# A change to a kernel

A Trainium2 kernel in Tile. Each change is traced through the code before it is run; then its result is given, and at the end why.

## The inputs

From the reference program:

~~~python
D_MODEL = 1024
BATCH = 1
SEQ = 1024
DEPTH = 1
DEC_BATCH = 8
DEC_SEQ = 4
PAST_LEN = 4096
PAGE_SIZE = 128
ATTN_WIDTH = D_MODEL // 2
HEAD_DIM = 64
N_HEADS = ATTN_WIDTH // HEAD_DIM
N_KV_HEADS = 2
GROUP = N_HEADS // N_KV_HEADS
KV_WIDTH = N_KV_HEADS * HEAD_DIM
WINDOW = 128
POOL_WIDTH = D_MODEL - ATTN_WIDTH
POOL_WINDOWS = (2, 4, 8, 16)
N_POOL_GROUPS = len(POOL_WINDOWS)
POOL_GROUP_WIDTH = POOL_WIDTH // N_POOL_GROUPS
POOL_STATE = max(POOL_WINDOWS) - 1
IN_WIDTH = ATTN_WIDTH + 2 * KV_WIDTH + POOL_WIDTH
MIX_WIDTH = ATTN_WIDTH + POOL_WIDTH
D_FF = ((8 * D_MODEL + 3 * 256 - 1) // (3 * 256)) * 256
PLE_DIM = 256
EPS = 1e-6
kernel_name = "hymba_pool_swa_sink_decoder_step"
_drawn_inputs = setup_inputs
def setup_inputs(seed: int = 0) -> dict:
    key = jax.random.key(seed)
    ks = jax.random.split(key, 24)
    f32 = jnp.float32
    def nrm(k, shape, scale):
        return jax.random.normal(k, shape, f32) * scale
    def gain(k, shape):
        return 1.0 + 0.1 * jax.random.normal(k, shape, f32)
    return {
        "x_prompt": nrm(ks[0], (BATCH, SEQ, D_MODEL), 1.0),
        "x_sample": nrm(ks[1], (DEC_BATCH, DEC_SEQ, D_MODEL), 1.0),
        "p_prompt": nrm(ks[2], (DEPTH, BATCH, SEQ, PLE_DIM), 1.0),
        "p_sample": nrm(ks[3], (DEPTH, DEC_BATCH, DEC_SEQ, PLE_DIM), 1.0),
        "cache_k": nrm(ks[4], (DEPTH, DEC_BATCH, WINDOW, N_KV_HEADS, HEAD_DIM), 1.0),
        "cache_v": nrm(ks[5], (DEPTH, DEC_BATCH, WINDOW, N_KV_HEADS, HEAD_DIM), 1.0),
        "state_pool": nrm(ks[6], (DEPTH, DEC_BATCH, POOL_STATE, POOL_WIDTH), 1.0),
        "norm_mix_pre": gain(ks[7], (DEPTH, D_MODEL)),
        "norm_mix_post": gain(ks[8], (DEPTH, D_MODEL)),
        "norm_ffn_pre": gain(ks[9], (DEPTH, D_MODEL)),
        "norm_ffn_post": gain(ks[10], (DEPTH, D_MODEL)),
        "w_in": nrm(ks[11], (DEPTH, D_MODEL, IN_WIDTH), D_MODEL ** -0.5),
        "w_out": nrm(ks[12], (DEPTH, MIX_WIDTH, D_MODEL), MIX_WIDTH ** -0.5),
        "attn_sinks": nrm(ks[13], (DEPTH, N_HEADS), 0.5),
        "w_pool": nrm(ks[14], (DEPTH, N_POOL_GROUPS, POOL_GROUP_WIDTH, POOL_GROUP_WIDTH), POOL_GROUP_WIDTH ** -0.5),
        "pool_scale": gain(ks[15], (DEPTH, POOL_WIDTH)),
        "w_gate": nrm(ks[16], (DEPTH, D_MODEL, D_FF), D_MODEL ** -0.5),
        "w_up": nrm(ks[17], (DEPTH, D_MODEL, D_FF), D_MODEL ** -0.5),
        "w_down": nrm(ks[18], (DEPTH, D_FF, D_MODEL), D_FF ** -0.5),
        "w_ple": nrm(ks[19], (DEPTH, PLE_DIM, D_MODEL), PLE_DIM ** -0.5),
        "w_ple_gate": nrm(ks[20], (DEPTH, D_MODEL, D_MODEL), D_MODEL ** -0.5),
    }
def setup_inputs(seed=0):
    import zlib
    import numpy as np
    out = dict(_drawn_inputs(seed))
    spreads = {}
    factors = {'attn_sinks': 8.0}
    for name, (base, spread) in spreads.items():
        noise = np.random.default_rng([zlib.crc32(name.encode()), seed]).standard_normal(out[name].shape)
        drawn = base * np.exp(spread * noise) if base else spread * noise
        out[name] = __import__('jax').numpy.asarray(drawn.astype(out[name].dtype))
    for name, factor in factors.items():
        out[name] = (out[name] * factor).astype(out[name].dtype)
    return out
~~~

## The kernel

This version passes the check below. Parts that the changes do not touch are left out, as marked.

~~~python
from contextlib import ExitStack
import numpy as np
import concourse.bass as bass
import concourse.tile as tile
from concourse import mybir
from concourse._compat import with_exitstack
from concourse.masks import make_identity
F32 = mybir.dt.float32
F32R = mybir.dt.float32r
AF = mybir.ActivationFunctionType
ALU = mybir.AluOpType
AX = mybir.AxisListType
P = 128
D = 1024
KC = D // P
SEQ = 1024
NDEC, DSEQ = 8, 4
T = SEQ + NDEC * DSEQ
G = 3
N = T // G
NS = (N,) * G
OFF = tuple(N * g for g in range(G + 1))
NX = N
TB = 3
WIN = 128
NB = SEQ // WIN
PW = (2, 4, 8, 16)
PST = 15
FFC = 22
SLAB = 2
NSLAB = FFC // SLAB
AHEAD = 5
LOOK = 4
PLE = 256
EPS = 1e-6
NEG = -1.0e30
UPRE = 16
UEXT = PST + DSEQ
ULEN = UPRE + SEQ + NDEC * UEXT
W_PAIRS = 4
W_RAW = 3
WARM = 8
A_SLOTS = 28
# ... lines 44 to 75 left out
):
    nc = tc.nc
    te, ve, se, ge = nc.tensor, nc.vector, nc.scalar, nc.gpsimd
    cpool = ctx.enter_context(tc.tile_pool(name="cpool", bufs=1))
    wpool = ctx.enter_context(tc.tile_pool(name="wpool", bufs=1))
    apool = ctx.enter_context(tc.tile_pool(name="apool", bufs=1))
    spool = ctx.enter_context(tc.tile_pool(name="spool", bufs=2))
    psum = ctx.enter_context(tc.tile_pool(name="psum", bufs=8, space=bass.MemoryType.PSUM))
    dpool = ctx.enter_context(tc.tile_pool(name="dpool", bufs=1, space=bass.MemoryType.DRAM))
    cnt = [0]
    def nm(s):
        cnt[0] += 1
        return f"{s}{cnt[0]}"
    def act_tile(shape, dt=F32, s="a"):
        return apool.tile(shape, dt, tag="a", bufs=A_SLOTS, name=nm(s))
    def half(g, dt=F32, s="h"):
        return act_tile([P, 4, NS[g]], dt, s)
    pinned = [False]
    def mt(out, src):
        ins = te.transpose(out, src, ident)
        if pinned[0]:
            tc.keep_in_program_order(ins)
    def mm(*args, **kw):
        ins = te.matmul(*args, **kw)
        if pinned[0]:
            tc.keep_in_program_order(ins)
    def bank():
        return psum.tile([P, 512], F32, tag="b", name=nm("b"))
    def tmp(n, s="t", dt=F32):
        return spool.tile([P, n], dt, tag="tmp", bufs=5, name=nm(s), padded_shape=[P, NX])
    def kept(s):
        return spool.tile([P, N], F32, tag="hk", bufs=4, name=nm(s))
    def const(shape, src=None, s="c", dt=F32):
        t = cpool.tile(shape, dt, name=nm(s))
        if src is not None:
            nc.scalar.dma_start(t, src)
        return t
    gn = const([P, 4, KC], gains)
    psc, skp, skd = const([P, 4]), const([P, 8]), const([P, 2])
    ident = const([P, P])
    make_identity(nc, ident)
    ones = const([P, P])
    ge.memset(ones, 1.0)
    ones_r = const([P, P], dt=F32R)
    ge.tensor_copy(ones_r, ones)
    epst = const([P, 1])
    ge.memset(epst, EPS)
    plan = []
    fixed = [False]
    def fix(ins):
        if fixed[0]:
            tc.keep_in_program_order(ins)
    def split(hi, lo, src):
        fix(se.copy(hi, src))
        fix(ve.tensor_tensor(lo, src, hi.bitcast(F32), op=ALU.subtract))
    raws, pairs = {}, {}
    def w_load(j, home=None):
        if j >= len(plan) or j in raws:
            return
        src, shape = plan[j]
        t = home(shape) if home else wpool.tile(shape, F32, tag="wr", bufs=W_RAW, name=nm("wr"))
        nc.sync.dma_start(t, src)
        raws[j] = t
    def w_tile(shape, s):
        return wpool.tile(shape, F32R, tag="wp", bufs=2 * W_PAIRS, name=nm(s))
    def w_split(j, home=None):
        if j >= len(plan) or j in pairs:
            return
        w_load(j)
        shape = plan[j][1]
        hi, lo = (home(shape, F32R) if home else w_tile(shape, s) for s in ("wh", "wl"))
        split(hi, lo, raws[j])
        pairs[j] = (hi, lo)
    def weights(j, ahead=W_PAIRS - 1):
        for i in range(j, j + ahead + 1):
            w_split(i)
            w_load(i + 1)
        return pairs[j]
    def add_plan(src, shape):
        plan.append((src, shape))
        return len(plan) - 1
    U0 = [add_plan(w_in[6 + c], [P, KC, P]) for c in range(4)]
    WK = add_plan(w_in[0], [P, KC, P])
    WV = add_plan(w_in[1], [P, KC, P])
    WQ = [add_plan(w_in[2 + c], [P, KC, P]) for c in range(4)]
    WOP = [add_plan(w_out_a[1, j], [P, 4, 256]) for j in range(2)]
    WOA, WO = [], []
    for _ in range(2):
        WOA.append([add_plan(w_out_a[0, j], [P, 4, 256]) for j in range(2)])
        WO.append([None] * 4 + [add_plan(w_out_b[m], [P, KC, P]) for m in range(4)])
    FIRST2 = tuple(range(NSLAB - 2 * AHEAD, NSLAB, 2))
    WALK = [(s, (2,)) for s in FIRST2]
    WALK += [(s, (0, 1) if s in FIRST2 else (0, 1, 2)) for s in range(NSLAB)]
    LAST2 = len(WALK) - 1
    ITEMS = []
    def item(kind, *js):
        ITEMS.append((kind, js))
        return len(ITEMS) - 1
    def direct_item(src, shape):
        return item("direct", add_plan(src, shape))
    WGU, WD = [], []
    def down_at(n, i):
        if not n or 2 not in WALK[n - 1][1]:
            return ()
        if 2 in WALK[n][1]:
            return () if i else (0, 1)
        return (i,)
    for n, (s, gs) in enumerate(WALK):
# ... lines 184 to 198 left out
    SETS = [list(range(i, min(i + 2, NSLAB))) for i in range(0, NSLAB, 2)]
    QUARTER = {"P1": "11", "P2": "12", "P4": "22"}
    FIVE, TWO = ("P1", "P4", "P2", "S3", "S2"), ("S1", "S4")
    OPERAND = {"P1": "B11", "P2": "B21", "P4": "T4", "S2": "T2", "S3": "T3", "S1": "T1", "S4": "B22"}
    STEPS = [(k, (0, 1)) for k in FIVE + TWO]
    STEPS += [(k, at) for at in ((2, 3), (4, 5)) for k in FIVE]
    STEPS += [(k, (2, 3, 4, 5)) for k in TWO]
    SUMS_AT = ["P2", "P2"] + ["P4"] * 4
    WDN = {}
    for k, at in STEPS:
        for e in at:
            WDN[k, e] = item("quarter" if k in QUARTER else "dsum", k, e, at if e == at[-1] else ())
    WPE = [[], []]
    def plan_ple(n, m):
        wp = direct_item(w_ple[m // 4], [P, 2, 512]) if m % 4 == 0 else WPE[n][-1][0]
        WPE[n].append((wp, direct_item(w_pg[m], [P, KC, P])))
    for m in range(KC):
        plan_ple(0, m)
    PAIRS = ((1, 0), (3, 2), (5, 4), (7, 6))
    W1 = {a: WPE[0][a] if a == KC - 1 else None for a, _ in PAIRS}
    wp1 = WPE[0][-1][0]
    wp0 = None
    for a in (5, 3, 1):
        if a == 3:
            wp0 = item("home", add_plan(w_ple[0], [P, 2, 512]))
        W1[a] = (wp0 if a < 4 else wp1), direct_item(w_pg[a], [P, KC, P])
    RAW2 = {}
    for a, b in PAIRS:
        ja = ITEMS[W1[a][1]][1][0] if a == 1 else add_plan(w_pg[a], [P, KC, P])
        RAW2[a] = ja, add_plan(w_pg[b], [P, KC, P])
    HALF = {1: item("half", RAW2[1][1])}
    W2 = {}
    for a, _ in PAIRS:
        if a < KC - 1:
            HALF[a + 2] = item("half", RAW2[a + 2][1])
        W2[a] = HALF[a], item("sums", *RAW2[a])
    made = {}
    until = [len(ITEMS)]
    quarters = {}
    def q_load(q, e):
        if (q, e) not in quarters:
            n = len(SETS[e])
            shape = [P, n, 512]
            if q == "11" and e > 1:
                t = wpool.tile(shape, F32, tag="wr", bufs=W_RAW, name=nm("wq"))
            else:
                t = act_tile(shape, s="wq")
            s0 = SETS[e][0]
            row, col = int(q[1]) - 1, int(q[0]) - 1
            nc.sync.dma_start(t, w_dn[s0 : s0 + n, col, :, row, :].rearrange("s p n -> p s n"))
            quarters[q, e] = t
        return quarters[q, e]
    def q_loads(kind, js):
        for q in {"P1": ("11",), "P4": ("22", "21"), "P2": ("12",)}.get(js[0], ()):
            q_load(q, js[1])
    def q_split(t):
        hl = w_tile(t.shape, "qh"), w_tile(t.shape, "ql")
        split(*hl, t)
        return hl
    def q_sum(k, e):
        out, a, b, op = {
            "S1": ("22", "21", "22", ALU.add),
            "S3": ("21", "11", "21", ALU.subtract),
            "S2": ("11", "22", "11", ALU.subtract),
            "S4": ("12", "12", "11", ALU.subtract),
        }[k]
        for i in range(len(SETS[e])):
            ge.tensor_tensor(*(q_load(q, e)[:, i, :] for q in (out, a, b)), op=op)
    def need(k, ahead=LOOK):
        for i in range(len(made), max(k + 1, min(k + ahead + 1, until[0]))):
            kind, js = ITEMS[i]
            if kind in ("direct", "home"):
                w_split(js[0], act_tile if kind == "home" else None)
                made[i] = pairs[js[0]]
            elif kind == "half":
                w_load(js[0])
                t = w_tile([P, KC, P], "w2")
                made[i] = t[:, 0:4, :], t[:, 4:8, :]
                split(*made[i], raws[js[0]][:, 4:8, :])
            elif kind == "quarter":
                made[i] = q_split(q_load(QUARTER[js[0]], js[1]))
                if js[0] == SUMS_AT[js[1]]:
                    for n in ("S1", "S3", "S2"):
                        for e in js[2]:
                            q_sum(n, e)
                if js[0] == "P2":
                    for e in js[2]:
                        q_sum("S4", e)
            elif kind == "dsum":
                out = {"S1": "22", "S3": "21", "S2": "11", "S4": "12"}[js[0]]
                made[i] = q_split(q_load(out, js[1]))
            else:
                for j in js:
                    w_load(j)
                made[i] = w_sums(*(raws[j] for j in js))
            for kind, js in ITEMS[i + 1 : i + 3]:
                if kind not in ("quarter", "dsum"):
                    for j in js:
                        w_load(j)
            for kind, js in ITEMS[i + 1 : i + 7]:
                if kind in ("quarter", "dsum"):
                    q_loads(kind, js)
        return made[k]
    def gemm(ps, ops, start=True, stop=True, onto=False):
        last = len(ops) - 1
        kw = dict(skip_group_check=True) if onto else {}
        start = start and not onto
        for i, (wh, wl, xh, xl) in enumerate(ops):
            mm(ps, wh, xh, start=start and i == 0, stop=False, **kw)
            mm(ps, wh, xl, start=False, stop=False, **kw)
            mm(ps, wl, xh, start=False, stop=stop and i == last, **kw)
    def ops8(w, xs):
        wh, wl = w
        return [
            (wh[:, k, :], wl[:, k, :], xs[k // 4][0][:, k % 4, :], xs[k // 4][1][:, k % 4, :])
            for k in range(KC)
        ]
    ordered = [True]
    def order(ins):
        if ordered[0]:
            tc.keep_in_program_order(ins)
    def rstd_steps(acc, wait=14, even=False):
        n = acc.shape[1]
        at = (0, P, n - P)
        sm = bank()
        for i, lo in enumerate(at + at[2:] * even):
            mm(sm[:, i : i + 1], acc[:, lo : lo + P], ones[:, 0:1], start=True, stop=True)
        sd = spool.tile([P, TB], F32, tag="sd", name=nm("sd"))
        se.activation(sd, sm[:, :TB], AF.Sqrt, bias=epst, scale=1.0 / D)
        ve.reciprocal(sd, sd)
        hl = spool.tile([P, 2, TB], F32R, tag="hl", name=nm("hl"))
        ve.tensor_copy(hl[:, 0], sd)
        ve.tensor_tensor(hl[:, 1], sd, hl[:, 0].bitcast(F32), op=ALU.subtract)
        dg = spool.tile([P, 2, 3 * P], F32R, tag="dg", name=nm("dg"))[:, :, :n]
# ... lines 333 to 339 left out
        )
        dg2 = lambda: ve.tensor_tensor(
            dg[:, :, 2 * P :],
            ident[:, P - rest :].unsqueeze(1).to_broadcast([P, 2, rest]),
# ... lines 344 to 349 left out
        ps = bank()
        for h in range(2):
            mm(ps[:, :n], ones_r, dg[:, h], start=h == 0, stop=h == 1)
        return ps[:, :n]
    def acc_tile(g):
        return spool.tile([P, NS[g]], F32, tag=f"acc{g}", bufs=1, name=nm("acc"))
    def sum_halves(sqs, g):
        a, b = sqs
        add = ve.tensor_tensor(a, a, b, op=ALU.add)
        if g == 1:
            order(add)
        ve.tensor_tensor(a[:, 0:2, :], a[:, 0:2, :], a[:, 2:4, :], op=ALU.add)
        acc = acc_tile(g)
        ve.tensor_tensor(acc, a[:, 0, :], a[:, 1, :], op=ALU.add)
        return acc
    def bc4(r):
        return r.unsqueeze(1).to_broadcast([P, 4, r.shape[1]])
    def load(dst, src, by=None):
        tc.keep_in_program_order((by or nc.sync).dma_start(dst, src))
    warm = bank()
    for _ in range(WARM):
        te.matmul(warm[:, :P], ones, ones, start=True, stop=True)
    xr = {}
    def x_load(g, h, parts=(4,)):
        xr[g, h] = half(g, s="xr")
        c = 0
        for n in parts:
            load(xr[g, h][:, c : c + n, :], x[:, 4 * h + c : 4 * h + c + n, OFF[g] : OFF[g + 1]])
            c += n
    xs, acc1, r1 = [[None] * 2 for _ in range(G)], [None] * G, [None] * G
    def x_operand(g, h, behind=False, cs=range(4)):
        t = xr[g, h]
        hi, lo = xs[g][h] = xs[g][h] or (half(g, F32R), half(g, F32R))
        for c in cs:
            gc = gn[:, 0, 4 * h + c : 4 * h + c + 1]
            fix(se.activation(hi[:, c, :], t[:, c, :], AF.Identity, scale=gc))
            ins = ve.scalar_tensor_tensor(
                lo[:, c, :], t[:, c, :], gc, hi[:, c, :].bitcast(F32), op0=ALU.mult, op1=ALU.subtract
            )
            (order if behind else fix)(ins)
    def x_squares(g):
        sqs = [xr[g, h] for h in range(2)]
        for t in sqs:
            fix(se.activation(t, t, AF.Square))
        acc1[g] = sum_halves(sqs, g)
    def u_load(c, h, by=None):
        j = U0[c]
        if h == 0:
            shape = plan[j][1]
            raws[j] = act_tile(shape) if c == 3 else wpool.tile(shape, F32, tag="wr", bufs=W_RAW, name=nm("wr"))
        load(raws[j][:, 4 * h : 4 * h + 4, :], plan[j][0][:, 4 * h : 4 * h + 4, :], by)
    def u_split(c, h):
        j = U0[c]
        if h == 0:
            pairs[j] = w_tile(plan[j][1], "wh"), w_tile(plan[j][1], "wl")
        split(*(t[:, 4 * h : 4 * h + 4, :] for t in pairs[j]), raws[j][:, 4 * h : 4 * h + 4, :])
    u_load(0, 0, nc.scalar)
    tc.keep_in_program_order(se.activation(const([P, 1]), epst, AF.Sqrt))
    x_load(0, 0, (1, 1, 2))
    for c in range(1, 4):
        u_load(c, 0)
    x_load(0, 1)
    for c in range(2):
        u_load(c, 1)
    x_load(1, 0)
    for c in range(2, 4):
        u_load(c, 1)
    x_load(1, 1)
    fixed[0] = True
    x_operand(0, 0, cs=range(1))
    u_split(0, 0)
    x_operand(0, 0, cs=range(1, 4))
    for c in range(1, 4):
        u_split(c, 0)
    x_operand(0, 1)
    for c in range(2):
        u_split(c, 1)
    x_load(2, 0)
    x_operand(1, 0)
    for c in range(2, 4):
        u_split(c, 1)
    x_squares(0)
    fixed[0] = False
    x_operand(1, 1)
    x_load(2, 1)
    for dst, src in ((psc, pscale), (skp, sink_p), (skd, sink_d)):
        load(dst, src)
    wpl = wpool.tile([P, 4, P], F32, tag="wr", bufs=W_RAW, name="wpl")
    nc.sync.dma_start(wpl, w_pool)
    mixp, mixa = [None] * G, [None] * G
    def mix_tiles(g):
        return half(g, F32R, "mh"), half(g, F32R, "ml")
# ... lines 442 to 450 left out
    def toks(a, g):
        lo, hi = UPRE + OFF[g], UPRE + min(SEQ, OFF[g + 1])
        parts = [(a[:, lo:hi], slice(0, hi - lo))]
        if hi - lo < NS[g]:
            d = a[:, UPRE + SEQ : ULEN].rearrange("p (b t) -> p b t", t=UEXT)
            parts.append((d[:, :, PST:], slice(hi - lo, NS[g])))
        return parts
    def like(a, v):
        return a.rearrange("p (b t) -> p b t", t=DSEQ) if len(v.shape) == 3 else a
# ... lines 460 to 464 left out
    def u_decode(c):
        return us[c][:, UPRE + SEQ : ULEN].rearrange("p (b t) -> p b t", t=UEXT)
    def u_prod(c, g, h):
        if h == 0:
            ups[c, g] = bank()
        ps = ups[c, g][:, : NS[g]]
        wh, wl = pairs[U0[c]]
        xh, xl = xs[g][h]
        for k in range(4):
            mm(ps, wh[:, 4 * h + k, :], xh[:, k, :], start=h == 0 and k == 0, stop=False)
            mm(ps, wh[:, 4 * h + k, :], xl[:, k, :], start=False, stop=False)
        for k in range(4):
            mm(ps, wl[:, 4 * h + k, :], xh[:, k, :], start=False, stop=h == 1 and k == 3)
    def u_evict(c, g):
        for v, cols in toks(us[c], g):
            ve.tensor_tensor(v, like(ups[c, g][:, cols], v), like(r1[g][:, cols], v), op=ALU.mult)
    def u_norm(steps, g):
        try:
            next(steps)
        except StopIteration as e:
            se.copy(acc1[g], e.value)
            r1[g] = acc1[g]
# ... lines 487 to 494 left out
    x_operand(2, 0, behind=True)
# ... lines 496 to 547 left out
    def u_mix(c):
        for g in range(G):
            ps = bank()
            hi, lo = mixp[g][0][:, c, :], mixp[g][1][:, c, :]
            gemm(ps[:, : NS[g]], [(wplh[:, c, :], wpll[:, c, :], hi, lo)])
            gc = psc[:, c : c + 1]
            se.activation(hi, ps[:, : NS[g]], AF.Identity, scale=gc)
            ve.scalar_tensor_tensor(lo, ps[:, : NS[g]], gc, hi.bitcast(F32), op0=ALU.mult, op1=ALU.subtract)
# ... lines 556 to 562 left out
        dst = qkv[i]
# ... lines 564 to 575 left out
    QS = P + DSEQ
# ... lines 577 to 603 left out
        at = lo_tok
# ... lines 605 to 615 left out
    def softmax(t, nh, scale, sk, nsk):
        mx = spool.tile([P, nh], F32, tag="mx", name=nm("mx"))
        ve.tensor_reduce(mx, t, axis=AX.X, op=ALU.max)
        nmx = spool.tile([P, nh], F32, tag="nmx", name=nm("nmx"))
        ve.scalar_tensor_tensor(nmx, mx, -scale, nsk, op0=ALU.mult, op1=ALU.min)
        es = spool.tile([P, nh], F32, tag="es", name=nm("es"))
        ve.tensor_tensor(es, sk, nmx, op=ALU.add)
        se.activation(es, es, AF.Exp)
        sm = spool.tile([P, nh], F32, tag="sm", name=nm("sm"))
# ... lines 625 to 628 left out
        ve.tensor_tensor(sm, sm, es, op=ALU.add)
# ... lines 630 to 632 left out
    def m4(i, n=4):
        return am[:, i, :].unsqueeze(1).to_broadcast([P, n, WIN])
    def v4(a):
        return a.rearrange("p (c k) -> p c k", k=WIN)
# ... lines 637 to 639 left out
        first = (b - w + 1) * WIN
# ... lines 641 to 666 left out
    def turned(b, t):
# ... lines 668 to 679 left out
        return ptx, pty
    def values(b, parts):
        ptx, pty = parts
        heads = [(slice(64 * kv, 64 * kv + 64), slice(4 * kv, 4 * kv + 4)) for kv in range(2)]
        if not b:
            o = bank()
            for cols, hs in heads:
                mm(o[cols, :], vtok[:, b, cols], ptx[:, hs, :], start=True, stop=True)
            put(o, 0, WIN)
            return
        os2 = [bank() for _ in range(2)]
        halves = [slice(0, 64), slice(64, P)]
        for cols, hs in heads:
            for o, qs in zip(os2, halves):
                mm(o[cols, :256], vmix[:, b, cols], ptx[:, hs, qs], start=True, stop=False)
        for kv, (cols, hs) in enumerate(heads):
            for i in range(2):
                lo = (i + kv) % 2
                qs = halves[lo]
                mm(os2[lo][cols, :256], vtok[qs, b - 1 + lo, cols], pty[qs, hs, qs], start=False, stop=True)
        for o, qs in zip(os2, halves):
            put(o, b * WIN + qs.start, 64)
    ckt = act_tile([P, NDEC, WIN])
    cvt = act_tile([P, NDEC, P])
    NK = WIN + NDEC * DSEQ
# ... lines 705 to 708 left out
    def dscores():
        t = act_tile([P, 2, NK])
        kvs = [(kv, slice(64 * kv, 64 * kv + 64), bank()) for kv in range(2)]
        for b in range(NDEC):
            for _, rows, ps in kvs:
                mm(ps[:, :WIN], qm[rows, b * P : (b + 1) * P], ckt[rows, b, :], start=b == 0, stop=b == NDEC - 1)
        for _, rows, ps in kvs:
            mm(ps[:, WIN:NK], qd[rows], kT[rows, SEQ:], start=True, stop=True)
        for kv, _, ps in kvs:
            ve.tensor_tensor(t[:, kv, :], ps[:, :NK], dmt[:, kv, :], op=ALU.add)
        softmax(t, 2, 0.125, skd, nskd)
        return t
    def dturned(t):
        pt = act_tile([P, 4, P])
        ps = bank()
        for kv in range(2):
            mt(ps[:, kv * P : (kv + 1) * P], t[:, kv, :WIN])
            mt(ps[: NDEC * DSEQ, (2 + kv) * P : (3 + kv) * P], t[:, kv, WIN:])
        two = ps.rearrange("p (k r) -> p k r", r=P)
        ve.tensor_copy(pt[:, 0:2, :], two[:, 0:2, :])
        ve.tensor_copy(pt[: NDEC * DSEQ, 2:4, :], two[: NDEC * DSEQ, 2:4, :])
        return pt
    def dvalues(pt, o):
# ... lines 732 to 735 left out
        for b in range(NDEC):
            for kv, cols in enumerate(heads):
                mm(
                    by_b(o[cols, :P])[:, :, b, :],
                    cvt[:, b, cols],
                    by_b(pt[:, kv, :])[:, :, b, :],
                    start=False,
                    stop=b == NDEC - 1,
                )
    def out_pool(m, g):
        wh, wl = weights(WOP[m // 2], 1)
        cols = slice((m % 2) * P, (m % 2 + 1) * P)
        ps = bank()
        hi, lo = mixp[g]
        gemm(ps[:, : NS[g]], [(wh[:, k, cols], wl[:, k, cols], hi[:, k, :], lo[:, k, :]) for k in range(4)])
        se.copy(ys[g][0][:, m, :], ps[:, : NS[g]])
    acc = [acc_tile(g) for g in range(G)]
    def squares_into(acc_g, src, first, pin=lambda ins: ins):
        if first:
            pin(se.activation(acc_g, src, AF.Square))
        else:
            sq = tmp(src.shape[-1], "sq")
            pin(se.activation(sq, src, AF.Square))
            pin(ve.tensor_tensor(acc_g, acc_g, sq, op=ALU.add))
    def out_attn(m, g):
        wh, wl = weights(WOA[g != 2][m // 2], 1)
        cols = slice((m % 2) * P, (m % 2 + 1) * P)
        ps = bank()
        hi, lo = mixa[g]
        gemm(ps[:, : NS[g]], [(wh[:, k, cols], wl[:, k, cols], hi[:, k, :], lo[:, k, :]) for k in range(4)])
        yv = ys[g][0][:, m, :]
        ve.tensor_tensor(yv, yv, ps[:, : NS[g]], op=ALU.add)
        squares_into(acc[g], yv, m == 0)
        se.activation(yv, yv, AF.Identity, scale=gn[:, 1, m : m + 1])
    def out_proj(m, g):
        w = weights(WO[g != 2][m], 0)
        ps = bank()
        if ys[g][1] is None:
            ys[g][1] = half(g, s="y")
        gemm(ps[:, : NS[g]], ops8(w, [mixa[g], mixp[g]]))
        se.activation(ys[g][1][:, m - 4, :], ps[:, : NS[g]], AF.Identity, scale=gn[:, 1, m : m + 1])
        squares_into(acc[g], ps[:, : NS[g]], False)
    fill = [(out_pool, m, g) for m in range(4) for g in (2, 0, 1)]
    fill += [(out_attn, m, 2) for m in range(4)] + [(out_proj, m, 2) for m in range(4, KC)]
    def filler(n):
        for _ in range(n):
            if fill:
                f, *at = fill.pop(0)
                f(*at)
# ... lines 785 to 801 left out
        parts = turned(a, t)
# ... lines 803 to 818 left out
    x1d = [[dpool.tile([P, 4, NS[g]], F32, name=nm("x1d")) for _ in range(2)] for g in range(G)]
# ... lines 820 to 823 left out
    def turn(n):
        now[0] += n
        for ch in [ch for ch in chains if ch[2]] or list(chains):
            while ch in chains and ch[1] <= now[0]:
                try:
                    load, wait = next(ch[0])
                except StopIteration:
                    chains.remove(ch)
                    break
                dve[0] = max(dve[0], now[0]) + load / share[0]
                ch[1] = dve[0] + wait
    def chain(steps, wait=0, alone=False):
        chains.append([steps, now[0] + wait, alone])
    def finish(ch_list):
        for ch in ch_list:
            for _ in ch[0]:
                pass
            chains.remove(ch)
# ... lines 842 to 874 left out
    def f_operand(src, g):
        hi, lo = half(g, F32R, "fh"), half(g, F32R, "fl")
        split(hi, lo, src)
        return hi, lo
    f7 = {}
    def t_sum(name):
        (b11, b21), (b12, b22) = ys[0], ys[1]
        out, a, b = {
            "T1": (b11, b12, b11),
            "T3": (b12, b22, b12),
            "T2": (b22, b22, b11),
            "T4": (b21, b21, b22),
        }[name]
        ve.tensor_tensor(out, a, b, op=ALU.subtract)
        f7[name] = f_operand(out, 0)
    pinned[0] = True
    chain(ffn_steps(2), 16, alone=True)
# ... lines 892 to 910 left out
    spilled = {}
    def hid_put(slot, ht):
        split(new_hid[0][:, slot, :], new_hid[0][:, SLAB + slot, :], ht)
    def stage(key, pair, src):
        e = next(i for i, ps in enumerate(SETS) if pair in ps)
        i = SETS[e].index(pair)
        if (key, e) not in staged:
            staged[key, e] = act_tile([P, 2, 2, N], F32R, "st")
        t = staged[key, e]
        split(t[:, 0, i, :], t[:, 1, i, :], src)
        if i == len(SETS[e]) - 1:
            spilled[key, e] = dpool.tile([P, 2, 2, N], F32, name=nm("xd"))
            if e < len(SETS) - 1:
                spill(key, e)
    def spill(key, e):
        n = len(SETS[e])
        nc.sync.dma_start(spilled[key, e][:, :, :n], staged[key, e][:, :, :n].bitcast(F32))
    evens = []
    def pair_put(pair, slot, h0, h1):
        def sub(out, a, b):
            ve.tensor_tensor(out, a, b, op=ALU.subtract)
        if slot == 0:
            stage("B11", pair, h0)
            sub(h0, h1, h0)
            stage("T1", pair, h0)
            evens[:] = h0, h1
            return
        t1, b12 = evens
        stage("B21", pair, h0)
        stage("B22", pair, h1)
        sub(t1, h1, t1)
        stage("T2", pair, t1)
        sub(h0, h0, t1)
        stage("T4", pair, h0)
        sub(b12, h1, b12)
        stage("T3", pair, b12)
    def w_sums(a1, a2):
        a11, a12, a21, a22 = a1[:, 0:4, :], a1[:, 4:8, :], a2[:, 0:4, :], a2[:, 4:8, :]
# ... lines 949 to 956 left out
        for src in (a1, a2):
            hl = w_tile([P, KC, P], "sh"), w_tile([P, KC, P], "sl")
            split(*hl, src)
            two.append(hl)
        (s24, s31) = two
        return {"S2": quarter(s24, 0), "S4": quarter(s24, 1), "S3": quarter(s31, 0), "S1": quarter(s31, 1)}
    def ops4(w, x):
        return [(w[0][:, k, :], w[1][:, k, :], x[0][:, k, :], x[1][:, k, :]) for k in range(4)]
    def quarter(w, h):
        return tuple(t[:, 4 * h : 4 * h + 4, :] for t in w)
    SUMS = [p[2] for ps in WGU for p in ps if p[2] is not None]
    until[0] = SUMS[0]
    def gate_up(items, pair, slot, gs, pending):
        ig, iu, is_ = items
        n = N
        def product(w, x, onto=None):
            ps = bank() if onto is None else onto
            gemm(ps[:, :n], ops4(w, x), onto=onto is not None)
            turn(12)
            return ps
        def direct(w):
            ps = bank()
            gemm(ps[:, :n], ops8(w, fs[2]))
            turn(24)
            return ps[:, :n]
        def add(out, a, ps):
            ve.tensor_tensor(out, a, ps[:, :n], op=ALU.add)
        wg = need(ig)
        if 0 in gs:
            p1 = tmp(n, "p1")
            ps1 = product(quarter(wg, 0), f7["B11"])
            se.copy(p1, ps1[:, :n])
            until[0] = next((a for a in SUMS if a > is_), len(ITEMS))
        if 2 in gs:
            sl = tmp(n, "sl")
            se.activation(sl, direct(wg), AF.Silu)
        elif 0 in gs:
            p4 = product(quarter(need(iu), 1), f7["T4"])
        if 0 in gs:
            c11 = tmp(n, "c11")
            se.activation(c11, product(quarter(wg, 1), f7["B21"], ps1)[:, :n], AF.Silu)
            pending()
        wu = need(iu)
        if 2 in gs:
            ve.tensor_tensor(sl, sl, direct(wu), op=ALU.mult)
            if slot == 0:
                new_hid[0] = half(2, F32R, "hid")
            hid_put(slot, sl)
        if 0 not in gs:
            pending()
            return
        if 2 in gs:
            p4 = product(quarter(wu, 1), f7["T4"])
        s = need(is_)
        add(p1, p1, product(s["S2"], f7["T2"]))
        u3 = kept("u3")
        add(u3, p1, product(s["S3"], f7["T3"]))
        c21 = kept("c21")
        add(c21, u3, p4)
        ve.tensor_tensor(c21, c21, c11, op=ALU.mult)
        p5 = product(s["S1"], f7["T1"])
        add(u3, u3, p5)
        add(p1, p1, p5)
        add(p1, p1, product(s["S4"], f7["B22"]))
        se.activation(p1, p1, AF.Silu)
        ve.tensor_tensor(u3, u3, p1, op=ALU.mult)
        pair_put(pair, slot, c21, u3)
    os_ = [None] * G
    def down(n, m):
        wh, wl = need(WD[n][m // 4])
        cols = slice((m % 4) * P, (m % 4 + 1) * P)
        ps = bank()
        v = ps[:, : NS[2]]
        h = hid[0]
        gemm(v, [(wh[:, k, cols], wl[:, k, cols], h[:, k, :], h[:, SLAB + k, :]) for k in range(SLAB)])
        turn(6)
        if os_[2] is None:
            os_[2] = [half(2, s="o") for h in range(2)]
        o = os_[2][m // 4][:, m % 4, :]
        if m not in begun:
            begun.add(m)
            se.copy(o, v)
        else:
            ve.tensor_tensor(o, o, v, op=ALU.add)
    begun = set()
    x2 = [[None] * 2 for _ in range(G)]
    x2s = [None] * G
    pls = [None] * G
    acc3 = [None] * G
    def finished(m, g, *pin):
        first = acc3[g] is None
        if first:
            acc3[g] = acc_tile(g)
        o = os_[g][m // 4][:, m % 4, :]
        squares_into(acc3[g], o, first, *pin)
        se.activation(o, o, AF.Identity, scale=gn[:, 3, m : m + 1])
    sums7 = {}
    xops = {}
    def x_get(n):
        if n < len(STEPS):
            k, at = STEPS[n]
            for e in at:
                key = OPERAND[k]
                if (key, e) not in xops:
                    w = len(SETS[e])
                    t = act_tile([P, 2, 2, N], F32R, "xo")
                    nc.sync.dma_start(t[:, :, :w].bitcast(F32), spilled[key, e][:, :, :w])
                    xops[key, e] = t
    def down7(n):
        k, at = STEPS[n]
        final = n >= len(STEPS) - len(FIVE + TWO)
        for i in range(n, n + 2):
            x_get(i)
        if k not in sums7:
            sums7[k] = half(0, s="u")
            if len(sums7) == len(FIVE + TWO):
                os_[0] = [sums7["P2"], sums7["P4"]]
                os_[1] = [sums7["P1"], sums7["S3"]]
        banks = [bank() for _ in range(4)] if len(at) > 2 else [None] * 4
        def part(j, e):
            wh, wl = need(WDN[k, e], 2)
            x = xops[OPERAND[k], e]
            cols = slice(j * P, (j + 1) * P)
            ops = [(wh[:, i, cols], wl[:, i, cols], x[:, 0, i, :], x[:, 1, i, :]) for i in range(len(SETS[e]))]
            gemm(banks[j][:, :N], ops, e == at[0], e == at[-1])
            turn(3 * len(ops))
        if len(at) > 2:
            for e in at[:-1]:
                for j in range(4):
                    part(j, e)
        for j in range(4):
            if len(at) > 2:
                part(j, at[-1])
            else:
                banks[j] = bank()
                for e in at:
                    part(j, e)
            v = banks[j][:, :N]
            u = {q: t[:, j, :] for q, t in sums7.items()}
            def add(out, a, b):
                ve.tensor_tensor(out, a, b, op=ALU.add)
            if n < len(FIVE + TWO):
                se.copy(u[k], v)
                continue
            add(u[k], u[k], v)
            if not final:
                continue
            if k == "P2":
                add(u["P2"], u["P1"], u["P2"])
                finished(j, 0)
            elif k == "S2":
                add(u["P1"], u["P1"], u["S2"])
                add(u["S3"], u["S3"], u["P1"])
                add(u["P4"], u["P4"], u["S3"])
                finished(4 + j, 0)
            elif k == "S1":
                add(u["S3"], u["S3"], u["S1"])
                add(u["P1"], u["P1"], u["S1"])
                finished(4 + j, 1)
            elif k == "S4":
                add(u["P1"], u["P1"], u["S4"])
                finished(j, 1)
    e7 = {}
    def e_sum(name):
        (b11, b21), (b12, b22) = x2[0], x2[1]
        (t1, t3), (t2, t4) = os_[0], os_[1]
        out, a, b = {
            "T1": (t1, b12, b11),
            "T3": (t3, b22, b12),
            "T2": (t2, b22, t1),
            "T4": (t4, b21, t2),
        }[name]
        ve.tensor_tensor(out, a, b, op=ALU.subtract)
        e7[name] = f_operand(out, 0)
    def ple_steps(g):
        pl = half(g, F32R, "pl")
        pls[g] = pl[:, 0:2, :], pl[:, 2:4, :]
        for k in range(2):
            pr = tmp(NS[g], "pr")
            nc.sync.dma_start(pr, p[:, k, OFF[g] : OFF[g + 1]])
            split(pl[:, k, :], pl[:, 2 + k, :], pr)
        x2s[g] = []
        for h in range(2):
            x2[g][h] = half(g, s="x2")
            nc.sync.dma_start(x2[g][h], x1d[g][h])
        r = yield from rstd_steps(acc3[g], 28)
        for h in range(2):
            yh, xh = os_[g][h], x2[g][h]
            ve.tensor_tensor(yh, yh, bc4(r), op=ALU.mult)
            ve.tensor_tensor(xh, xh, yh, op=ALU.add)
            yield 20, 0
            if g == 2:
                x2s[g].append(f_operand(xh, g))
            elif (g, h) != (1, 0):
                e7[f"B{h + 1}{g + 1}"] = f_operand(xh, g)
            yield 10, 0
        if g == 1:
            for name in ("T1", "T2", "T3", "T4"):
                e_sum(name)
                yield 20, 0
    def downs(n, halves):
        hid[:] = old_hid
        for h in halves:
            for m in range(4 * h, 4 * h + 4):
                down(n, m)
    for n, (s, gs) in enumerate(WALK):
        if n == AHEAD:
            finish(list(chains))
        old_hid = list(new_hid)
        for i in range(SLAB):
            if n == len(WALK) - 1:
                x_get(i)
            gate_up(WGU[n][i], s, i, gs, lambda: downs(n - 1, down_at(n, i)))
    old_hid = list(new_hid)
    downs(LAST2, (0, 1))
    for k in OPERAND.values():
        spill(k, len(SETS) - 1)
    share[0] = 0.3
    for n in range(len(STEPS) - 2):
        down7(n)
        for m in {3: range(3), 4: range(3, KC)}.get(n, ()):
            finished(m, 2, tc.keep_in_program_order)
        if n == 4:
            chain(ple_steps(2), 30)
    finish(list(chains))
    early = {}
    def embed(wp, m, g):
        ph, pl = pls[g]
        wh, wl = need(wp)
        cols = slice((m % 4) * P, (m % 4 + 1) * P)
        pp = bank()
        gemm(pp[:, :N], [(wh[:, k, cols], wl[:, k, cols], ph[:, k, :], pl[:, k, :]) for k in range(2)])
        turn(6)
        return pp[:, :N]
    def embed_early(wp, m, g, tiles=[None, None]):
        if m % 4 == 0:
            tiles[m // 4] = half(g, s="pp")
        v = tiles[m // 4][:, m % 4, :]
        se.copy(v, embed(wp, m, g))
        early[m, g] = v
    def ple_end(gate, wp, m, g, parts=1, into=None):
        pp = early.pop((m, g)) if (m, g) in early else embed(wp, m, g)
        xm = x2[g][m // 4][:, m % 4, :]
# ... lines 1200 to 1211 left out
    def ple_out(m, g):
        wp, w = WPE[0][m]
        need(wp)
        pg = bank()
        gemm(pg[:, :N], ops8(need(w), x2s[g]))
        turn(24)
        ple_end(pg[:, :N], wp, m, g)
    def product(w, x):
        ps = bank()
        gemm(ps[:, :N], ops4(w, x))
        turn(12)
        return ps[:, :N]
    p1s = []
    def ple_first(a):
        wp, w = W1[a]
        need(wp)
        wg = need(w)
        if not p1s:
            p1s.append(half(0, s="p1"))
        ps = bank()
        gemm(ps[:, :N], ops4(quarter(wg, 0), e7["B11"]))
        turn(12)
        se.copy(p1s[0][:, a // 2, :], ps[:, :N])
        yield
        gemm(ps[:, :N], ops4(quarter(wg, 1), e7["B21"]), onto=True)
        turn(12)
        ple_end(ps[:, :N], wp, a, 0)
    def ple_rest(a, b):
        w, js = W2[a]
        p1 = p1s[0][:, a // 2, :]
        def add(out, x, ps):
            ve.tensor_tensor(out, x, ps, op=ALU.add)
        a22 = need(w)
        p4 = product(a22, e7["T4"])
        s = need(js)
        add(p1, p1, product(s["S2"], e7["T2"]))
        early_s4 = b < KC - 2
        if early_s4:
            s4 = product(s["S4"], e7["B22"])
        u3 = tmp(N, "u3")
        add(u3, p1, product(s["S3"], e7["T3"]))
        if early_s4:
            add(p1, p1, s4)
        c21 = tmp(N, "c21")
        add(c21, u3, p4)
        ple_end(c21, None, b, 0)
        p5 = product(s["S1"], e7["T1"])
        add(u3, u3, p5)
        add(p1, p1, p5)
        ple_end(u3, None, b, 1)
        if early_s4:
            ple_end(p1, None, a, 1)
        else:
            ple_end(product(s["S4"], e7["B22"]), None, a, 1, parts=2, into=p1)
    chain(ple_steps(0), 84)
    down7(len(STEPS) - 2)
    down7(len(STEPS) - 1)
    share[0] = 0.7
    chain(ple_steps(1), 56)
    for m in range(KC):
        ple_out(m, 2)
        embed_early(WPE[0][m][0], m, 0)
    finish(chains[:-1])
    until[0] = W2[1][1]
    firsts = [ple_first(a) for a in (7, 5, 3, 1)]
    def embeds(wp, ms):
        for m in ms:
            embed_early(wp, m, 1)
    next(firsts[0])
    next(firsts[1])
    list(firsts[0])
    embeds(W1[7][0], range(4, KC))
    next(firsts[2])
    list(firsts[1])
    next(firsts[3])
    list(firsts[2])
    until[0] = len(ITEMS)
    for a, _ in PAIRS[1:]:
        for j in RAW2[a]:
            w_load(j, act_tile if j != RAW2[3][1] else None)
    embeds(W1[1][0], range(4))
    list(firsts[3])
    finish(list(chains))
    for a, b in PAIRS:
        ple_rest(a, b)
_OUTS = [
    ("y", (P, KC, T)),
    ("kp", (P, WIN)),
    ("vp", (P, P)),
# ... lines 1301 to 1314 left out
    tiles = lambda w: w.reshape(w.shape[0] // P, P, w.shape[1] // P, P).transpose(2, 1, 0, 3)
# ... lines 1316 to 1334 left out
        "w_pg": tiles(i["w_ple_gate"][0]),
# ... lines 1336 to 1348 left out
def kernel(**inputs):
# ... lines 1350 to 1353 left out
    for name, a in _layout(inputs).items():
        arrays[f"in_{name}_dram"] = a
        args.append(nc.dram_tensor(f"in_{name}_dram", a.shape, mybir.dt.from_np(a.dtype), kind="ExternalInput").ap())
    for name, shape in _OUTS:
        args.append(nc.dram_tensor(f"out_{name}_dram", shape, F32, kind="ExternalOutput").ap())
# ... lines 1359 to 1375 left out
~~~

## The check

Each version is built for the chip and then run in the instruction-level simulator with its race detector on. The run must end, and the outputs must be finite and agree with the reference within bounds. A version can fail by a data race, a semaphore race, a deadlock, NaN or inf, wrong values, a read of memory that it has not written, or a refusal by the build. The simulator fills memory that was never written with NaN and refuses most reads of bytes that still belong to an earlier tile. Tile gives a tile its slot at its first write; tiles of one tag take their slots in the order in which the code first writes them, while other ready work may be reordered; a deadlock over slots is found when the kernel is built.

## Change 1, to the kernel above

~~~diff
--- before.py
+++ after.py
@@ -214,7 +214,7 @@
         WPE[n].append((wp, direct_item(w_pg[m], [P, KC, P])))
     for m in range(KC):
         plan_ple(0, m)
-    PAIRS = ((1, 0), (3, 2), (5, 4), (7, 6))
+    PAIRS = ((7, 6), (1, 0), (3, 2), (5, 4))
     W1 = {a: WPE[0][a] if a == KC - 1 else None for a, _ in PAIRS}
     wp1 = WPE[0][-1][0]
     wp0 = None
@@ -224,13 +224,16 @@
         W1[a] = (wp0 if a < 4 else wp1), direct_item(w_pg[a], [P, KC, P])
     RAW2 = {}
     for a, b in PAIRS:
-        ja = ITEMS[W1[a][1]][1][0] if a == 1 else add_plan(w_pg[a], [P, KC, P])
-        RAW2[a] = ja, add_plan(w_pg[b], [P, KC, P])
-    HALF = {1: item("half", RAW2[1][1])}
+        if a == KC - 1:
+            RAW2[a] = tuple(ITEMS[WPE[0][m][1]][1][0] for m in (a, b))
+        else:
+            ja = ITEMS[W1[a][1]][1][0] if a == 1 else add_plan(w_pg[a], [P, KC, P])
+            RAW2[a] = ja, add_plan(w_pg[b], [P, KC, P])
+    HALF = {KC - 1: WPE[0][KC - 2][1]}
     W2 = {}
-    for a, _ in PAIRS:
-        if a < KC - 1:
-            HALF[a + 2] = item("half", RAW2[a + 2][1])
+    for (a, _), (nxt, _) in zip(PAIRS, PAIRS[1:] + PAIRS[:1]):
+        if nxt < KC - 1:
+            HALF[nxt] = item("half", RAW2[nxt][1])
         W2[a] = HALF[a], item("sums", *RAW2[a])
     made = {}
     until = [len(ITEMS)]
@@ -353,59 +356,60 @@
         return ps[:, :n]
     def acc_tile(g):
         return spool.tile([P, NS[g]], F32, tag=f"acc{g}", bufs=1, name=nm("acc"))
-    def sum_halves(sqs, g):
+    def sum_halves(sqs, g, pin=lambda ins: ins):
         a, b = sqs
-        add = ve.tensor_tensor(a, a, b, op=ALU.add)
+        add = pin(ve.tensor_tensor(a, a, b, op=ALU.add))
         if g == 1:
             order(add)
-        ve.tensor_tensor(a[:, 0:2, :], a[:, 0:2, :], a[:, 2:4, :], op=ALU.add)
+        pin(ve.tensor_tensor(a[:, 0:2, :], a[:, 0:2, :], a[:, 2:4, :], op=ALU.add))
         acc = acc_tile(g)
-        ve.tensor_tensor(acc, a[:, 0, :], a[:, 1, :], op=ALU.add)
+        pin(ve.tensor_tensor(acc, a[:, 0, :], a[:, 1, :], op=ALU.add))
         return acc
     def bc4(r):
         return r.unsqueeze(1).to_broadcast([P, 4, r.shape[1]])
-    def load(dst, src, by=None):
-        tc.keep_in_program_order((by or nc.sync).dma_start(dst, src))
+    def load(dst, src):
+        tc.keep_in_program_order(nc.sync.dma_start(dst, src))
+    tc.keep_in_program_order(se.activation(const([P, 1]), epst, AF.Sqrt))
     warm = bank()
     for _ in range(WARM):
         te.matmul(warm[:, :P], ones, ones, start=True, stop=True)
     xr = {}
-    def x_load(g, h, parts=(4,)):
+    def x_load(g, h, n=1):
         xr[g, h] = half(g, s="xr")
-        c = 0
-        for n in parts:
-            load(xr[g, h][:, c : c + n, :], x[:, 4 * h + c : 4 * h + c + n, OFF[g] : OFF[g + 1]])
-            c += n
+        for c in range(0, 4, 4 // n):
+            cs = slice(c, c + 4 // n)
+            k = slice(4 * h + c, 4 * h + c + 4 // n)
+            load(xr[g, h][:, cs, :], x[:, k, OFF[g] : OFF[g + 1]])
     xs, acc1, r1 = [[None] * 2 for _ in range(G)], [None] * G, [None] * G
-    def x_operand(g, h, behind=False, cs=range(4)):
+    def x_operand(g, h, behind=False):
         t = xr[g, h]
-        hi, lo = xs[g][h] = xs[g][h] or (half(g, F32R), half(g, F32R))
-        for c in cs:
+        hi, lo = half(g, F32R), half(g, F32R)
+        for c in range(4):
             gc = gn[:, 0, 4 * h + c : 4 * h + c + 1]
             fix(se.activation(hi[:, c, :], t[:, c, :], AF.Identity, scale=gc))
             ins = ve.scalar_tensor_tensor(
                 lo[:, c, :], t[:, c, :], gc, hi[:, c, :].bitcast(F32), op0=ALU.mult, op1=ALU.subtract
             )
             (order if behind else fix)(ins)
+        xs[g][h] = hi, lo
     def x_squares(g):
         sqs = [xr[g, h] for h in range(2)]
         for t in sqs:
             fix(se.activation(t, t, AF.Square))
         acc1[g] = sum_halves(sqs, g)
-    def u_load(c, h, by=None):
+    def u_load(c, h):
         j = U0[c]
         if h == 0:
             shape = plan[j][1]
             raws[j] = act_tile(shape) if c == 3 else wpool.tile(shape, F32, tag="wr", bufs=W_RAW, name=nm("wr"))
-        load(raws[j][:, 4 * h : 4 * h + 4, :], plan[j][0][:, 4 * h : 4 * h + 4, :], by)
+        load(raws[j][:, 4 * h : 4 * h + 4, :], plan[j][0][:, 4 * h : 4 * h + 4, :])
     def u_split(c, h):
         j = U0[c]
         if h == 0:
             pairs[j] = w_tile(plan[j][1], "wh"), w_tile(plan[j][1], "wl")
         split(*(t[:, 4 * h : 4 * h + 4, :] for t in pairs[j]), raws[j][:, 4 * h : 4 * h + 4, :])
-    u_load(0, 0, nc.scalar)
-    tc.keep_in_program_order(se.activation(const([P, 1]), epst, AF.Sqrt))
-    x_load(0, 0, (1, 1, 2))
+    u_load(0, 0)
+    x_load(0, 0, 2)
     for c in range(1, 4):
         u_load(c, 0)
     x_load(0, 1)
@@ -416,9 +420,8 @@
         u_load(c, 1)
     x_load(1, 1)
     fixed[0] = True
-    x_operand(0, 0, cs=range(1))
     u_split(0, 0)
-    x_operand(0, 0, cs=range(1, 4))
+    x_operand(0, 0)
     for c in range(1, 4):
         u_split(c, 0)
     x_operand(0, 1)
@@ -750,13 +753,13 @@
         gemm(ps[:, : NS[g]], [(wh[:, k, cols], wl[:, k, cols], hi[:, k, :], lo[:, k, :]) for k in range(4)])
         se.copy(ys[g][0][:, m, :], ps[:, : NS[g]])
     acc = [acc_tile(g) for g in range(G)]
-    def squares_into(acc_g, src, first, pin=lambda ins: ins):
+    def squares_into(acc_g, src, first):
         if first:
-            pin(se.activation(acc_g, src, AF.Square))
+            se.activation(acc_g, src, AF.Square)
         else:
             sq = tmp(src.shape[-1], "sq")
-            pin(se.activation(sq, src, AF.Square))
-            pin(ve.tensor_tensor(acc_g, acc_g, sq, op=ALU.add))
+            se.activation(sq, src, AF.Square)
+            ve.tensor_tensor(acc_g, acc_g, sq, op=ALU.add)
     def out_attn(m, g):
         wh, wl = weights(WOA[g != 2][m // 2], 1)
         cols = slice((m % 2) * P, (m % 2 + 1) * P)
@@ -966,7 +969,7 @@
         return tuple(t[:, 4 * h : 4 * h + 4, :] for t in w)
     SUMS = [p[2] for ps in WGU for p in ps if p[2] is not None]
     until[0] = SUMS[0]
-    def gate_up(items, pair, slot, gs, pending):
+    def gate_up(items, pair, slot, gs, pending, late=None):
         ig, iu, is_ = items
         n = N
         def product(w, x, onto=None):
@@ -1020,7 +1023,10 @@
         add(p1, p1, product(s["S4"], f7["B22"]))
         se.activation(p1, p1, AF.Silu)
         ve.tensor_tensor(u3, u3, p1, op=ALU.mult)
-        pair_put(pair, slot, c21, u3)
+        if late is None:
+            pair_put(pair, slot, c21, u3)
+        else:
+            late.append((pair, slot, c21, u3))
     os_ = [None] * G
     def down(n, m):
         wh, wl = need(WD[n][m // 4])
@@ -1043,12 +1049,20 @@
     x2s = [None] * G
     pls = [None] * G
     acc3 = [None] * G
-    def finished(m, g, *pin):
+    def finished_all(g):
+        sqs = [half(g, s="sq") for _ in range(2)]
+        for sq, o in zip(sqs, os_[g]):
+            tc.keep_in_program_order(se.activation(sq, o, AF.Square))
+        acc3[g] = sum_halves(sqs, g, tc.keep_in_program_order)
+        for m in range(KC):
+            o = os_[g][m // 4][:, m % 4, :]
+            se.activation(o, o, AF.Identity, scale=gn[:, 3, m : m + 1])
+    def finished(m, g):
         first = acc3[g] is None
         if first:
             acc3[g] = acc_tile(g)
         o = os_[g][m // 4][:, m % 4, :]
-        squares_into(acc3[g], o, first, *pin)
+        squares_into(acc3[g], o, first)
         se.activation(o, o, AF.Identity, scale=gn[:, 3, m : m + 1])
     sums7 = {}
     xops = {}
@@ -1159,6 +1173,7 @@
         for h in halves:
             for m in range(4 * h, 4 * h + 4):
                 down(n, m)
+    late = []
     for n, (s, gs) in enumerate(WALK):
         if n == AHEAD:
             finish(list(chains))
@@ -1166,18 +1181,19 @@
         for i in range(SLAB):
             if n == len(WALK) - 1:
                 x_get(i)
-            gate_up(WGU[n][i], s, i, gs, lambda: downs(n - 1, down_at(n, i)))
+            last = late if (n, i) == (LAST2, SLAB - 1) else None
+            gate_up(WGU[n][i], s, i, gs, lambda: downs(n - 1, down_at(n, i)), last)
     old_hid = list(new_hid)
     downs(LAST2, (0, 1))
+    pair_put(*late[0])
     for k in OPERAND.values():
         spill(k, len(SETS) - 1)
     share[0] = 0.3
     for n in range(len(STEPS) - 2):
         down7(n)
-        for m in {3: range(3), 4: range(3, KC)}.get(n, ()):
-            finished(m, 2, tc.keep_in_program_order)
-        if n == 4:
-            chain(ple_steps(2), 30)
+        if n == 2:
+            finished_all(2)
+            chain(ple_steps(2), 40)
     finish(list(chains))
     early = {}
     def embed(wp, m, g):
@@ -1242,10 +1258,12 @@
         def add(out, x, ps):
             ve.tensor_tensor(out, x, ps, op=ALU.add)
         a22 = need(w)
+        if a == KC - 1:
+            a22 = quarter(a22, 1)
         p4 = product(a22, e7["T4"])
         s = need(js)
         add(p1, p1, product(s["S2"], e7["T2"]))
-        early_s4 = b < KC - 2
+        early_s4 = (a, b) != PAIRS[-1]
         if early_s4:
             s4 = product(s["S4"], e7["B22"])
         u3 = tmp(N, "u3")
@@ -1272,7 +1290,9 @@
         ple_out(m, 2)
         embed_early(WPE[0][m][0], m, 0)
     finish(chains[:-1])
-    until[0] = W2[1][1]
+    until[0] = W2[7][1]
+    for a in (3, 1):
+        w_load(ITEMS[W1[a][1]][1][0], act_tile)
     firsts = [ple_first(a) for a in (7, 5, 3, 1)]
     def embeds(wp, ms):
         for m in ms:
@@ -1286,9 +1306,9 @@
     next(firsts[3])
     list(firsts[2])
     until[0] = len(ITEMS)
-    for a, _ in PAIRS[1:]:
+    for a, _ in PAIRS[2:]:
         for j in RAW2[a]:
-            w_load(j, act_tile if j != RAW2[3][1] else None)
+            w_load(j, act_tile)
     embeds(W1[1][0], range(4))
     list(firsts[3])
     finish(list(chains))
~~~

### Trace

1. Hunks in order.
- `PAIRS` starts with (7, 6); `RAW2[7]` reuses the plan entries of `WPE[0][7]` and `WPE[0][6]`; `HALF[7]` is the direct item of m=6. Tags `wr` (3 slots), `wp` (8 slots).
- `sum_halves` gains `pin`; all loads go on `nc.sync`; the Sqrt warm-up moves up; `x_load(0, 0, 2)`; `x_operand` whole; `u_split(0, 0)` first. Tags `a`, `wr`, `wp`.
- `squares_into` loses `pin`.
- `gate_up` defers the last `pair_put` past `downs(LAST2, (0, 1))`. Tags `hk` (4), `a`, DRAM `spilled`.
- `finished_all(2)` at n=2 replaces `finished(m, 2)`. Two new `a` tiles, tag `acc2`.
- `ple_rest` takes `quarter(a22, 1)` for a=7; `early_s4` follows `PAIRS[-1]`.
- `until[0] = W2[7][1]`; raws of `W1[3]`, `W1[1]` and `RAW2[3]`, `RAW2[5]` go to `a`.

2. Prologue. `x_load(0, 0, 2)` gives c=0, 2: chunks 0:2 and 2:4, full cover. `u_split(0, 0)` reads `raws[j][:, 0:4]`, loaded by `u_load(0, 0)`. The moved Sqrt reads `epst`, memset earlier in program order. Each pinned op depends only on loads and other work written before it, so no cycle forms here.

3. Deferred `pair_put`. Slot 1 uses `evens` (c21, u3 of slot 0) and its own c21, u3: four `hk` tiles, equal to `bufs=4`. `down` allocates `bank()` and `half`, never `kept`. `pair_put(*late[0])` stands before `spill(k, len(SETS) - 1)`, so `staged[key, 5]` and `spilled[key, 5]` exist when spilled. The `x_get(i)` calls at the last n fetch STEPS 0, 1, sets e=0, 1 only. Closed by that order.

4. `finished_all(2)`. `os_[2]` is complete after `downs(LAST2, (0, 1))`. Both `sq` halves are written fully by Square before `sum_halves` reads them; the in-place gain scaling follows the squares on the same tiles. `acc3[2]` is set before `chain(ple_steps(2), 40)` can step. Two `a` slots are added briefly; the live count of 28 cannot be formed from the printed lines.

5. Item order in the PLE part. D0..D7 (gate m, with embed items E0 before D0, E4 before D4), then D5', H (home, `a` tiles), D3', D1'. The zip loop gives (7→1): half1, sums7; (1→3): half3, sums1; (3→5): half5, sums3; (5→7): sums5. `W2[a]` finds `HALF[a]` set each time.

6. Is `made[D6]` (pair in `wp`) still held when `ple_rest(7, 6)` reads it? It is now read as `a22` in `p4 = product(a22, e7["T4"])`. `wp` first writes in order, two tiles each: E4, D4, D5, D6, D7, D5', D3', D1', then half1 (one tile), sums7 (four tiles). H takes none. E4 is `wp1`, read up to `embeds(W1[7][0], range(4, KC))` and by `ple_end(.., wp, a, 0)`; `ple_end` is partly left out, but its first line pops `early[m, 0]`, which `embed_early` filled for all m, so no new embed there.

7. `until[0]` before the `ple_out` loop: in `gate_up` it ends at `len(ITEMS)` after the last SUMS. So `need(w)` looks 4 ahead: m=6 (`need(D6)`) makes D7, D5', H, D3'; m=7 makes D1'. Program order of splits: D1' is split inside `ple_out(7, 2)`. Half1 is index D7+5, outside that window.

8. Live `wp` tiles when D1' must be split. E4: last read at `embeds(W1[7][0], ..)`. D6: now read at `ple_rest(7, 6)`. D7: read by `firsts[0]`. D5': `firsts[1]`. D3': `firsts[2]`. D1': `firsts[3]`. Slots go out in write order: E4, D6, D7, D5' fill all 8 once D4 and D5 are released. D3' needs a release. D7 frees after `list(firsts[0])`, E4 after the embeds, D5' after `list(firsts[1])`. None of these depends on D3' by data, so D3' and D1' can wait: then D6, D3', D1' and one free pair remain. Half1 takes one tile, made by `need` in `next(firsts[1])` or earlier, since its index is below `until[0]` = sums7. In the passing code D6 freed after `ple_out(6)`; one pair less is free now.

9. Does waiting survive `pinned[0] = True`? Matmuls keep program order unless an omitted line resets it; splits are pinned only under `fixed[0]`, so ACT and DVE work may pass a blocked split. PE order: firsts0a (D7), firsts1a (D5'), firsts0b, embeds (E4), firsts2a (D3'): D7 is released by then, so D3' fits. Firsts3a needs D1': E4 is released. Sums7 needs 4 tiles beside D6 (2) and half1 (1): 7 of 8 once D3' and D1' go, or after p4. The `wp` count closes.

10. Raws in `wr`. `RAW2[7]` = raws of D7 and D6, loaded by `w_load(j)` with no home, so in `wr`, and now live until `w_sums` of sums7. That pins 2 of 3 slots. `RAW2[1][0]` is the raw of D1', live until sums1. The diff means to move it with `w_load(ITEMS[W1[a][1]][1][0], act_tile)` for a in (3, 1). That line stands after the `ple_out` loop.

11. Does the move take effect? `w_load` returns at `j in raws`. By step 7, D3' and D1' were already made in the loop, provided `until[0]` is `len(ITEMS)` there. In `gate_up`: `until[0] = next((a for a in SUMS if a > is_), len(ITEMS))`; the last pair has no later SUMS, giving `len(ITEMS)`. No printed line lowers it before the loop. Both raws are therefore in `wr` and the new calls do nothing. The prefetch `ITEMS[i + 1 : i + 3]` after making D1' also loads the raws of half1 (R0 = `RAW2[1][1]`, gate 0) into `wr`, and sums7's (already loaded).

12. `wr` write order: D6, D7, D5', H, D3', D1', R0. D6 and D7 hold two slots; D5', H, D3' pass through the third one by one, each freed by its split. D1' then takes the third and holds it until sums1. R0 needs a slot: free only after `w_sums` of sums7 has read D7 and D6 (the sums and the final splits into `wp`).

13. What does sums7 wait on? Its four `w_tile`s come after half1's tile in tag `wp`: half1 is the earlier item, and `t = w_tile([P, KC, P], "w2")` is first written by `split(*made[i], raws[js[0]][:, 4:8, :])`, which reads R0. Tiles of one tag are first written in code order, so sums7's `sh`/`sl` wait for half1's split. The reads `split(*hl, src)` for `src in (a1, a2)` keep D7 and D6 live until then. Cycle: R0 load waits for a `wr` slot → holders D6, D7 wait for the sums7 splits → these wait for half1's first write → half1 waits for R0. The third holder, D1', waits for sums1, which reads R0 too. In the passing code `wr` held only D1', R0 and gate 2's raw at that point, three slots, with D6 and D7 freed at once.

14. Had the a=1 move worked, D1' would sit in `a` and R0 would fit the third slot; the author's count rests on that, and steps 7 and 11 show it is missed, since `need(D7)` with `LOOK = 4` reaches D5', H, D3', D1' exactly.

15. Remaining places. `quarter(a22, 1)` gives chunks 4:8 of gate 6 as hi and lo, matching a half item. `early_s4` is false only for (5, 4), now last. `RAW2[3]`, `RAW2[5]` go to `a` unless prefetched: making half1 looks at sums7 and half3, so `RAW2[3][1]` lands in `wr` as well, behind R0, which adds pressure but comes later.

16. Weighing. The `wr`/`wp` slot cycle of step 13 follows from printed lines on every schedule and precedes any run; possible `a` pressure ranks below and would fail the same way. The forecast is a deadlock over slots, reported when the kernel is built.

Verdict before the run: it deadlocks (chance of passing: 10 in 100).

### Result

The version deadlocked.

~~~text
DeadlockException: Deadlock detected!
Tile wr1673_10419 (needed by I-10420, InstDMACopy from kernel.py::137) is waiting for a slot of tag 'wr' of pool 'wpool' (bufs=3); all of that tag's slots are held by wr1617_10113, wr1634_10193, wr1665_10365.
If the tiles on a line above must be live at the same time, raise bufs= for their tag or give some of them another tag.
  line 1379, in kernel: with tile.TileContext(nc) as tc:
~~~

## Trying a fix

Step 13 found this fault, and steps 11 and 14 its origin. In tag 'wr' of pool 'wpool' (bufs=3), wr1673 is most likely the raw of gate 0, and wr1617, wr1634 and wr1665 those of D6, D7 and D1'. D1' must reach `act_tile` before a prefetch takes it.

~~~diff
--- before.py
+++ after.py
@@ -1287,4 +1287,5 @@
     share[0] = 0.7
     chain(ple_steps(1), 56)
+    until[0] = W1[5][1]
     for m in range(KC):
         ple_out(m, 2)
~~~

With `until[0]` at D5', the loop stops at D7, whose prefetch loads only D5' and H. D3' and D1' are then first loaded by the existing `act_tile` calls, so D6, D7 and gate 0 fill the three `wr` slots, and `RAW2[3][1]` waits only for sums7. The risk is tag `a`: H and two raws now follow part of `ple_steps(1)`. A count of roughly 26 to 28 of 28 slots makes it tight, but releases do not depend on the waiting tiles. Chance of passing: 77 in 100.

The patched version passed the check.

The run confirms that the cycle over `wr` is gone and that the slots suffice; the patched version was not run on a chip. The patch cures the fault, giving up the loop's look-ahead past D7. Against "whose prefetch loads only D5' and H", making D6 had already loaded D5'. The count of 26 to 28 guessed at left-out lines. `RAW2[3][1]` still reaches `wr` by prefetch, so its `w_load(j, act_tile)` does nothing.

## Why change 1 failed

By the check's rule, tiles of one tag are first written in code order, so the four tiles of `w_sums` stand behind the half item's tile, and a raw that the sums must read keeps its slot until then. Before the change, gates 7 and 6 were reloaded for their sums at the end, and their first raws were freed at their direct splits.

On a chip. The build stops while the instructions are being ordered, so no program exists and nothing reaches a chip.

The trace in hindsight. Steps 11 to 13 decided it. Step 7 is false in "m=6 (`need(D6)`) makes D7, D5', H, D3'": D7 and D5' are made at m=4, H at m=5, only D3' at m=6. Step 11 places R0's load "after making D1'"; it is issued after making D3', at m=6. Neither alters the cycle. Step 9 rested on `pinned` staying set through left-out lines, step 6 on the partly printed `ple_end`. The patched version's pass settles, for the build, that tags `wp` (steps 8, 9) and `a` (step 4) do not deadlock. Step 15's added pressure, `RAW2[3][1]` in `wr`, remains there and is harmless: it can wait for the sums of gates 7 and 6.

To carry over. When a change extends a raw tile's life and moves another tile to a different tag through a load helper that returns if already loaded, find which call loads it first, look-ahead prefetch included. Then count the long-lived holders against the tag's `bufs`. A full tag is a fault only where no holder can be released without the tile that waits.
